# A change to a kernel

A Trainium2 kernel in raw Bass. Each change is traced through the code before it is run; then its result is given, and at the end why.

## The inputs

From the reference program:

~~~python
D_MODEL = 2048
BATCH = 1
SEQ = 256
DEPTH = 1
POOL_WINDOWS = (2, 4, 8, 16)
POOL_GROUPS = 4
POOL_WIDTH = D_MODEL // 2
POOL_GROUP_DIM = POOL_WIDTH // POOL_GROUPS
GLA_HEADS = 4
GLA_KEY_DIM = D_MODEL // 2
GLA_VALUE_DIM = D_MODEL
GLA_HEAD_K = GLA_KEY_DIM // GLA_HEADS
GLA_HEAD_V = GLA_VALUE_DIM // GLA_HEADS
GLA_GATE_RANK = 16
GLA_GATE_TAU = 16.0
GLA_CHUNK = 64
D_FF = -(-8 * D_MODEL // (3 * 256)) * 256
N_BRANCHES = 2
EPS = 1e-6
IN_SIZES = (POOL_WIDTH, GLA_KEY_DIM, GLA_KEY_DIM, GLA_VALUE_DIM, GLA_GATE_RANK, GLA_VALUE_DIM, N_BRANCHES * D_MODEL)
D_IN = sum(IN_SIZES)
DEPTH_2 = 2
MEM_TOKENS = 256
ROPE_THETA = 10000.0
Q_BLOCK = 128
MLA_HEADS = D_MODEL // 256
QK_NOPE_DIM = 128
QK_ROPE_DIM = 64
QK_HEAD_DIM = QK_NOPE_DIM + QK_ROPE_DIM
V_HEAD_DIM = 128
Q_LORA_RANK = D_MODEL // 4
KV_LORA_RANK = D_MODEL // 8
MLA_WIDTH = MLA_HEADS * V_HEAD_DIM
CONV_WIDTH = D_MODEL // 4
CONV_K = 3
MEM_HEADS = 4
MEM_HEAD_DIM = D_MODEL // 16
def setup_inputs(seed=0):
    out = dict(first_inputs(seed))
    for name, value in second_inputs(seed + 1).items():
        if name != "x":
            out[name + "_2"] = value
    return out
def setup_inputs(seed=0):
    import zlib
    import numpy as np
    out = dict(_drawn_inputs(seed))
    spreads = {}
    factors = {'b_branch_gates': 8.0,
     'q_norm_g_2': 8.0,
     'kv_norm_g_2': 8.0,
     'mem_norm_g_2': 8.0,
     'post_norm_g_2': 3.627}
    for name, (base, spread) in spreads.items():
        noise = np.random.default_rng([zlib.crc32(name.encode()), seed]).standard_normal(out[name].shape)
        drawn = base * np.exp(spread * noise) if base else spread * noise
        out[name] = __import__('jax').numpy.asarray(drawn.astype(out[name].dtype))
    for name, factor in factors.items():
        out[name] = (out[name] * factor).astype(out[name].dtype)
    return out
~~~

## The kernel

This version passes the check below. Parts that the changes do not touch are left out, as marked.

~~~python
from contextlib import ExitStack
import numpy as np
import concourse.bass as bass
from concourse import mybir
F32 = mybir.dt.float32
F32R = mybir.dt.float32r
I32 = mybir.dt.int32
ACT = mybir.ActivationFunctionType
ALU = mybir.AluOpType
AX = mybir.AxisListType
T = 256
DM = 2048
# ... lines 13 to 37 left out
def shape_constants():
# ... lines 39 to 54 left out
    for g, w in enumerate((2, 4, 8, 16)):
        for t in range(256):
            lo = max(t + 1 - w, 0)
# ... lines 58 to 67 left out
def weight_groups(a):
# ... lines 69 to 95 left out
    def down(part):
        c0, n = PARTS[part]
        rows = a["w_ffn_down"][0][c0 * 512:(c0 + n) * 512, :]
# ... lines 99 to 109 left out
    for l in range(2):
# ... lines 111 to 113 left out
        def uq(j):
# ... lines 115 to 144 left out
        self.first, self.end, self.evac, self.slabs, self.slab_at = {}, {}, {}, [], []
# ... lines 146 to 180 left out
SQ = counted([*((f"h{h}", 2) for h in range(4)), ("wo0", 2), ("wo1", 2), ("wo2", 2), ("wo3", 2),
              ("r0", 8), *((f"d{c}", 2) for c in range(4)), ("r1", 8),
              *((f"{n}0", 2) for n in ("ql", "kv")), *((f"o0{c}", 2) for c in range(4)), ("r2", 8),
              *((f"{n}1", 2) for n in ("ql", "kv")), *((f"o1{c}", 2) for c in range(4))])
# ... lines 185 to 188 left out
RP = counted([("tab", 21), *(x for l in range(2) for x in ((f"kv{l}", 7), *((f"uq{l}{j}", 6) for j in range(4))))])
BETWEEN = ("mv1", "mk1")
ADDS, TURNS = (4, 6, 8, 11), 9
# ... lines 192 to 204 stand in the diff
        self.engine, self.seen = engine, {}
    def wait_ge(self, sem, value):
        if self.seen.get(id(sem), 0) < value:
            self.seen[id(sem)] = value
            self.engine.wait_ge(sem, value)
class Memory:
    pass
def buffers(nc, ctx):
    m = Memory()
    base = 1152
    def at(name, shape, off, dt=F32):
        return nc.alloc_sbuf_tensor_at(name, shape, dt, offset=base + int(off * 1024))
    def halves(name, nk, off_h, off_l):
        return at(name + "h", [128, nk, T], off_h, F32R), at(name + "l", [128, nk, T], off_l, F32R)
    RA, RB, RC = 68, 100, 132
    m.pm = [ctx.enter_context(nc.psum_tensor(f"pm{i}", [128, 2, 512], F32)) for i in range(2)]
    m.pb = {i: ctx.enter_context(nc.psum_tensor(f"pb{i}", [128, 512], F32)) for i in (4, 5, 6, 7)}
# ... lines 222 to 280 left out
    m.fT = [halves("fT0", 12, RA, RA + 12), halves("fT1", 12, RC + 40, RC + 52)]
    m.BC2 = at("BC2", [128, DM], RA + 24)
# ... lines 283 to 286 left out
    m.yT = halves("yT", 16, RA, RA + 16)
    m.qlT = halves("qlT", 4, RA + 8, RA + 24)
    m.kvT = halves("kvT", 2, RA + 6, RA + 22)
    m.qT = [halves(f"qT{i}", 2, RC + 16 + 4 * i, RC + 18 + 4 * i) for i in range(2)]
    m.qTr = [halves(f"qTr{i}", 1, RC + 24 + 2 * i, RC + 25 + 2 * i) for i in range(2)]
# ... lines 292 to 294 left out
    m.vt = at("vt", [128, 2, 8, 128], RC + 36)
    m.gates = [at(f"gt{i}", [128, 2, 512], RC + 44 + 4 * i) for i in range(4)]
    m.S2 = [at(f"s2{i}", [128, 2, 512], RC + 60 + 4 * i) for i in range(2)]
# ... lines 298 to 304 stand in the diff
    m.rtmp = [at(f"rt{i}", [128, 2, 2, 32], 220 + 0.5 * i) for i in range(4)]
    m.cosT = at("cosT", [128, 2, 32], 222)
    m.sinT = at("sinT", [128, 2, 32], 222.25)
# ... lines 308 to 313 left out
    m.acts = {"hT": m.hT, "paT": m.paT, "mixT": m.mixT, "memT": m.memT, "x2T": m.x2T, "fT0": m.fT[0], "fT1": m.fT[1],
              "xT3": m.xT3, "qlT": m.qlT, "kvT": m.kvT, "yT": m.yT}
# ... lines 316 to 349 left out
    return next(i for i, (_, end) in enumerate(PIECES) if k < end)
def ready(p, act, k, layer):
    if act in ("hT", "x2T", "xT3"):
        n = {"hT": 0, "x2T": 0, "xT3": 16 * (layer + 1)}[act]
# ... lines 354 to 359 left out
        return "mem_l", k // 4 + 1 if act == "memT" else {"memA": 4, "memB": 20}[act] + k + 1
    if act in ("qlT", "kvT"):
        return act[:2] + "_l", (4 if act == "qlT" else 2) * layer + k + 1
# ... lines 363 to 369 stand in the diff
    x_in = a["x"].rearrange("b (h p) d -> p (b h) d", p=128)
    def load(j):
        g, kts, _ = p.slabs[j]
        r = m.raw[j % NRAW][:, 0:len(kts) * g.n].rearrange("p (k n) -> p k n", n=g.n)
        o = 0
        for ap, n in g.cols:
            if j >= NRAW:
                w.wait_ge(s["lo"], p.split[j - NRAW])
# ... lines 378 to 385 left out
    def memory_again(n):
        for c in range(4):
            yield p.first[MEM_FROM[n]] + MEM_LOADS[n][c]
            if n:
                w.wait_ge(s["mm"], p.end["mv1"])
                w.wait_ge(s["y_l"], 5)
# ... lines 392 to 405 left out
    def background():
# ... lines 407 to 418 left out
        for n in range(8):
# ... lines 420 to 425 left out
            else:
# ... lines 427 to 433 left out
                w.wait_ge(s["ev_d"], p.evac[f"g{'ab'[br]}{c - 1}"])
# ... lines 435 to 451 left out
            e.dma_start(m.X[:, :, part(c)], x_in[:, :, part(c)]).then_inc(s["d_x"], 16)
        yield p.end["d20"] + 1
        w.wait_ge(s["mm"], p.end["mv0"])
# ... lines 455 to 460 stand in the diff
            if l == 0:
                yield from memory_again(1)
    for j in range(NRAW):
# ... lines 464 to 466 left out
    e.dma_start(m.gain[:, 16:G_END], gains[:, 16:G_END]).then_inc(s["d_gain"], 16)
    e.dma_start(m.ident[:, :], cst[:, C_ID:C_ID + 128]).then_inc(s["d_id"], 16)
# ... lines 469 to 480 left out
    for half in range(2):
# ... lines 482 to 496 left out
        for half in range(2):
# ... lines 498 to 500 left out
        for half in range(2):
# ... lines 502 to 520 left out
    for half in range(2):
# ... lines 522 to 524 left out
def tensor_program(nc, s, m, p):
    e = nc.tensor
    w = Waits(e)
    pb, ident = m.pb, m.ident
    bank = {}
    def free(b):
        if b in bank:
            w.wait_ge(s[bank[b][0]], bank[b][1])
    def turn(b, j, src):
        w.wait_ge(s["d_id"], 16)
        for half in range(2):
            o = j * T + half * 128
            ins = e.transpose(pb[b][:, o:o + 128], src[half], ident[:, :])
        return ins
    def turn_pair(b, src, f0):
        for j in range(2):
            ins = turn(b, j, [src[:, half, (f0 + j) * 128:(f0 + j + 1) * 128] for half in range(2)])
        return ins
    def row_sums(at0, src, sem, value, done, stat):
# ... lines 544 to 547 left out
        for half in range(2):
            ins = e.matmul(pb[5][:, half:half + 1], src[:, half * 128:half * 128 + 128], m.ones, start=True, stop=True)
        ins.then_inc(s[done], 1)
        bank[5] = ("st_v", RS[stat])
    def pool(c):
        for i in range(2):
# ... lines 554 to 558 left out
            for f in range(2):
# ... lines 560 to 562 left out
                ins = e.matmul(pb[4 + i][:, o + 128:o + T], late, win[:, 1, 128:T], start=False, stop=True,
                               skip_group_check=True)
            ins.then_inc(s["pool_m"], 1)
        for i in range(2):
# ... lines 567 to 570 left out
            for f in range(2):
                o, cols = pb[4 + i][:, f * T:(f + 1) * T], slice(f * 128, (f + 1) * 128)
                for h in range(2):
# ... lines 574 to 576 left out
                    ins = e.matmul(o, wh[:, cols], dl, start=False, stop=(h == 1))
# ... lines 578 to 590 left out
    def head(h):
        V, E = m.HV[h], m.E
# ... lines 593 to 597 left out
        for half in range(2):
            for ft in range(2):
                c0, o = h * 256 + ft * 128, half * 256 + ft * 128
                ins = e.matmul(pb[4][:, o:o + 128], m.la[:, half, c0:c0 + 128], m.cM[:, half * 128:half * 128 + 128],
                               start=True, stop=True)
        ins.then_inc(s["sc_m"], 1)
        bank[4] = ("g_c", 2 * h + 1)
        for i in range(2):
# ... lines 606 to 608 left out
            for j in range(4):
                for ft in range(2):
                    ins = e.matmul(pb[4 + i][:, j * 128:j * 128 + 128], E[:, 4 * i + j, 0, ft, :], E[:, 4 * i + j, 1, ft, :],
# ... lines 612 to 617 left out
        for half, of in ((0, ((0, 0),)), (1, ((2, 0), (1, 1)))):
            for i, (block, rows) in enumerate(of):
                for n, (x, y) in enumerate(((0, 0), (0, 1), (1, 0))):
                    ins = e.matmul(pb[4 + half][:, :], m.ATS[x][:, block, :], V[y][:, rows, :], start=(i == 0 and n == 0),
                                   stop=(block < 2 and n == 2))
            ins.then_inc(s["av_m"], 1)
        bank[4], bank[5] = ("on_d", 2 * h + 1), ("on_d", 2 * h + 2)
# ... lines 625 to 647 left out
    def lat_turns(l, name, n, at0):
        S = m.S2[S2_OF[name]]
# ... lines 650 to 657 left out
    def attention(l, r, which):
        idx = 2 * (6 * l + r)
        if which == 0:
# ... lines 661 to 663 left out
            if r < 2:
# ... lines 665 to 667 left out
                for ln in range(2):
                    h = 2 * r + ln
                    for qh in range(2):
# ... lines 671 to 673 left out
                        ins = e.matmul(o, m.qmT[1][:, h, qs], m.mkS[0][:, h, :], start=False, stop=True)
                    ins.then_inc(s["sc"], 1)
            else:
# ... lines 677 to 681 left out
                for ln in range(2):
                    for qh in range(2):
# ... lines 684 to 688 left out
                        ins = e.matmul(o, m.qTr[j][ln][:, 0, qs], m.kpeT[1][:, 0, :], start=False, stop=True)
                    ins.then_inc(s["sc"], 1)
        if which == 1:
            for ln in range(2):
                free(6 + ln)
                w.wait_ge(s["ex"], 2 * (idx + ln) + 2)
                for kk in range(2):
                    ins = turn(6 + ln, kk, [m.P[ln][:, qh, kk * 128:kk * 128 + 128] for qh in range(2)])
                ins.then_inc(s["pt_t"], 1)
                bank[6 + ln] = ("pt_c", idx + ln + 1)
        if which == 2:
            for ln in range(2):
                h = 2 * r + ln if r < 2 else 2 * (r - 2) + ln
                w.wait_ge(s["pt_c"], idx + ln + 1)
                for qh in range(2):
                    for kk in range(2):
                        v = m.mv[l][:, kk, h * 128:h * 128 + 128] if r < 2 else m.vt[:, kk, h, :]
                        ins = e.matmul(pb[4 + ln][:, qh * 128:qh * 128 + 128], m.PT[ln][:, kk, qh * 128:qh * 128 + 128], v,
                                       start=(kk == 0), stop=(kk == 1))
                ins.then_inc(s["pv"], 1)
                bank[4 + ln] = ("ys", 2 * (idx + ln) + 2)
        if which == 3 and r == 5:
            for ln in range(2):
# ... lines 712 to 731 stand in the diff
        yield from lat_turns(l, "kv", 1, L + 39)
        yield L + 41
        free(7)
        w.wait_ge(s["rp"], RP[f"kv{l}"])
        turn(7, 0, [m.kpd[:, half, :] for half in range(2)]).then_inc(s["kp_t"], 1)
        bank[7] = ("kp_l", l + 1)
        for i in range(2):
            yield L + 50 + 2 * i
            free(6 + i)
            w.wait_ge(s["ev_a"], p.evac[f"qm{l}"])
            turn_pair(6 + i, m.S2[S2_OF["qm"]], 2 * i).then_inc(s["qm_t"], 1)
            bank[6 + i] = ("qm_l", 2 * l + i + 1)
        for r in range(2):
# ... lines 745 to 770 stand in the diff
            w.wait_ge(s["ev_d"], p.evac[f"xi{l}"])
            turn_pair(6 + i, m.S2[0], 2 * i).then_inc(s["u_t"], 1)
            bank[6 + i] = ("u_c", 2 * l + i + 1)
        for i in range(2):
            yield L + 186 + i
            free(6 + i)
            w.wait_ge(s["ev_d"], p.evac[f"gb{l}_"])
            turn_pair(6 + i, m.gates[2], 2 * i).then_inc(s["gb_t"], 1)
            bank[6 + i] = ("gbm", 2 * l + i + 1)
# ... lines 780 to 801 left out
    for i, g in enumerate(p.groups):
# ... lines 803 to 806 left out
        for k in g.kts:
# ... lines 808 to 811 left out
            if k == g.kts[0] and i >= 2:
                before = p.groups[i - 2]
# ... lines 814 to 832 left out
            if g.swap:
# ... lines 834 to 837 left out
                ins = e.matmul(o, hs, al[:, kk, :], start=False, stop=last)
            elif n == 0:
                for x, y, sem in ((ah, h, "hi"), (al, h, "hT_l"), (ah, l, "lo")):
                    w.wait_ge(s[sem], 1)
                    for half in range(2):
                        ins = e.matmul(acc[:, half, :], x[:, 0, half * 128:half * 128 + 128], y[:, c], start=(sem == "hi"),
                                       stop=False)
            elif g.name.startswith("ukv"):
# ... lines 846 to 851 left out
                for half in range(2):
# ... lines 853 to 855 left out
                    ins = e.matmul(o, al[:, kk, t], h[:, c], start=False, stop=last, skip_group_check=True)
            else:
                for half in range(1 if g.name == LAST else 2):
# ... lines 859 to 862 left out
                    ins = e.matmul(o, al[:, kk, t], h[:, c], start=False, stop=last)
# ... lines 864 to 879 left out
def scalar_program(nc, s, m, xT, lead, p):
# ... lines 881 to 897 left out
    def view(b, n=2):
        return m.pb[b][:, 0:n * T].rearrange("p (n t) -> p n t", t=T)
# ... lines 900 to 905 left out
        for half in range(2):
# ... lines 907 to 918 left out
    def taken(i, name, dst, func=ACT.Copy, scale=None, n=512):
        acc = m.pm[p.groups.index(p.g[name]) % 2]
        w.wait_ge(s["mm"], p.end[name])
        for half in range(2):
            e.activation(dst[:, half, 0:n], acc[:, half, 0:n], func, scale=m.rs[scale][:, half:half + 1]
                         ).then_inc(s["ev_a"], 1)
    def out_squares(name, key, c):
        acc = m.pm[p.groups.index(p.g[name]) % 2]
        w.wait_ge(s["mm"], p.end[name])
        for half in range(2):
            squares(acc[:, half, :], m.ssq[key][:, half * 4 + c:half * 4 + c + 1])
    def out_last(name, dst):
        acc = m.pm[p.groups.index(p.g[name]) % 2]
        for half in range(2):
            e.activation(dst[:, half, part(3)], acc[:, half, :], ACT.Copy).then_inc(s["ev_a"], 1)
    def attention(l, r, which):
        idx = 2 * (6 * l + r)
        if which == 0:
            for ln in range(2):
# ... lines 938 to 944 left out
                for qh in range(2):
                    e.activation(m.P[ln][:, qh, :], m.pb[4 + ln][:, qh * T:qh * T + T], ACT.Exp, bias=nb[:, qh:qh + 1],
                                 scale=scale, accum_out=ls[:, qh:qh + 1]).then_inc(s["ex"], 1)
        if which == 1 and r == 5:
            for ln in range(2):
# ... lines 950 to 982 stand in the diff
        w.wait_ge(s["mm"], p.end[name])
        w.wait_ge(s["sc"], 12 * l + 4)
        w.wait_ge(s["pv"], 12 * l + 4)
        if j >= 2:
            w.wait_ge(s["sc"], 12 * l + 2 * j + 2)
        e.activation(m.vt[:, :, 2 * j:2 * j + 2, :], acc[:, 1, :].rearrange("p (a h d) -> p a h d", a=2, h=2), ACT.Copy
                     ).then_inc(s["uk_c"], 1)
        e.activation(m.kT[j % 2][0][:, :, :], acc[:, 0, :].rearrange("p (n t) -> p n t", n=2), ACT.Copy
                     ).then_inc(s["uk_c"], 1)
    def gate_taken(l, g):
        w.wait_ge(s["rstd"], RS[f"r{l + 1}"])
        if l:
            w.wait_ge(s["ys"], 24)
            w.wait_ge(s["gb_t"], 2)
            w.wait_ge(s["mk_t"], 4)
        taken(0, f"gt{l}{g}", m.gates[g], ACT.Silu, f"r{l + 1}")
    def memory_high(n, c):
        yield p.first[MEM_FROM[n]] + MEM_SPLITS[n][c]
        if n:
            w.wait_ge(s["ys"], 24)
            w.wait_ge(s["gb_t"], 2)
# ... lines 1004 to 1015 left out
        for half in range(2):
            squares(m.X[:, half, part(c)], m.ssq[f"r{r}"][:, half * 4 + c:half * 4 + c + 1])
    def layer(l):
        L = p.first[f"ql{l}"]
# ... lines 1020 to 1028 left out
        if l:
            for i in range(2):
                yield L + 10 + 2 * i
                w.wait_ge(s["mem_l"], 36)
                w.wait_ge(s["mk_t"], 2 + i + 1)
                e.activation(m.mkT[1][:, 2 * i:2 * i + 2, :], view(6 + i), ACT.Copy).then_inc(s["mk_c"], 1)
        yield p.end[f"ql{l}"]
        w.wait_ge(s["mem_l"], 20 + 16 * l)
# ... lines 1037 to 1043 stand in the diff
            squares(m.S2[0][:, half, :], m.ssq[f"ql{l}"][:, half:half + 1])
        for i in range(2):
            yield L + 20 + i
            w.wait_ge(s["ql_t"], 2 * l + i + 1)
            high_gain(6 + i, m.qlT[0], 2 * i, f"q{l}", 2 * i, "ql_h")
        yield p.end[f"kv{l}"]
        taken(0, f"kv{l}", m.S2[1], scale=f"r{r}", n=320)
        for half in range(2):
            w.wait_ge(s["ev_a"], p.evac[f"kv{l}"])
            squares(m.S2[1][:, half, 0:256], m.ssq[f"kv{l}"][:, half:half + 1])
        yield L + 37
        w.wait_ge(s["rstd"], RS[f"kv{l}"])
        for half in range(2):
            e.activation(m.S2[1][:, half, 0:256], m.S2[1][:, half, 0:256], ACT.Copy, scale=m.rs[f"kv{l}"][:, half:half + 1]
                         ).then_inc(s["kv_s"], 1)
        yield L + 40
        w.wait_ge(s["kv_t"], l + 1)
        high_gain(6, m.kvT[0], 0, f"kv{l}", 0, "kv_h")
        w.wait_ge(s["mk_c"], 2 * l + 2)
        e.activation(m.mkS[0][:, :, :], m.mkT[l][:, :, :], ACT.Copy).then_inc(s["mk_h"], 1)
# ... lines 1064 to 1067 left out
        e.activation(m.kpeT[0][:, :, :], view(7, 1), ACT.Copy).then_inc(s["kp_c"], 1)
# ... lines 1069 to 1071 left out
        taken(0, f"qm{l}", m.S2[0], scale=f"r{r}")
        for i in range(2):
            yield L + 51 + 2 * i
            w.wait_ge(s["qm_t"], 2 * l + i + 1)
            e.activation(m.qmT[0][:, 2 * i:2 * i + 2, :], view(6 + i), ACT.Copy).then_inc(s["qm_c"], 1)
# ... lines 1077 to 1080 left out
        yield p.end[f"uq{l}0"]
        uq_taken(l, 0)
        yield L + ROUNDS[0][3] + 1
# ... lines 1084 to 1092 stand in the diff
        gate_taken(l, 0)
        yield p.end[f"uq{l}1"]
# ... lines 1095 to 1104 stand in the diff
            if rr < 4:
                yield p.end[f"gt{l}{rr - 1}"]
# ... lines 1107 to 1113 stand in the diff
            attention(l, rr, 1)
            if rr < 4:
                yield p.end[f"uq{l}{rr}"]
                uq_taken(l, rr)
# ... lines 1118 to 1129 stand in the diff
            w.wait_ge(s["pv"], 12 * l + 4)
            e.activation(m.uT[l][:, 2 * i:2 * i + 2, :], view(6 + i), ACT.Copy).then_inc(s["u_c"], 1)
        for i in range(2):
            yield L + 187 + i
            w.wait_ge(s["mm"], p.end[f"uq{l}3"])
            w.wait_ge(s["gbm"], 2 * l + i + 1)
            e.activation(m.yT[0][:, 8 + 2 * i:10 + 2 * i, :], m.cT[l][:, 2 * i:2 * i + 2, :], ACT.Copy
                         ).then_inc(s["c_h"], 1)
# ... lines 1138 to 1153 left out
    def background():
        for k in range(16):
            yield k - 1 if k < 2 else k // 2
            w.wait_ge(s[f"d_t{piece(k)}"], 16)
            e.activation(m.hT[0][:, k, :], m.xT[:, k, :], ACT.Copy, scale=m.lead[:, k:k + 1]).then_inc(s["hT_h"], 1)
# ... lines 1159 to 1193 left out
        for h in range(4):
# ... lines 1195 to 1214 left out
            G = m.pb[4][:, :].rearrange("p (h f t) -> p h f t", h=2, f=2)
# ... lines 1216 to 1242 left out
        for c in range(4):
            for br in range(2):
                yield p.end[f"g{'ab'[br]}{c}"] + 2
                G = m.ring[2 * (c % 2) + br]
# ... lines 1247 to 1351 left out
def vector_program(nc, s, m, p):
# ... lines 1353 to 1355 left out
    def view(b, n=2):
        return m.pb[b][:, 0:n * T].rearrange("p (n t) -> p n t", t=T)
    def turn(src, at0, sem, written, value):
        yield at0
        w.wait_ge(s[written], value)
        for row in range(4):
            of = src[32 * row:32 * row + 32, :, :].rearrange("p h (k r c) -> p h k r c", r=4, c=32)
            for r in range(4):
                if r % 2 == 0:
                    yield at0 + 2 * row + r // 2
                to = m.turned[32 * r:32 * r + 32, :, :].rearrange("p k (h a t) -> p h k a t", h=2, a=4)
                ins = e.transpose(to[:, :, :, row, :], of[:, :, :, r, :])
        ins.then_inc(s[sem], 1)
# ... lines 1369 to 1371 left out
    def low_across(h):
        w.wait_ge(s["d_gain"], 16)
        for k in range(4):
            w.wait_ge(s["oT_h"], 4 * h + k + 1)
            for half in range(2):
                hi, lo = (x[:, k, half * 128:half * 128 + 128].rearrange("p (a t) -> p a t", a=4) for x in m.oT[h])
                ins = e.scalar_tensor_tensor(lo, m.across[:, :, k, half, :], m.gcol("gla", k), hi.bitcast(F32), ALU.mult,
# ... lines 1379 to 1384 left out
    def low(b, dst, k0, n, after, value, sem):
        w.wait_ge(s[after], value)
        e.tensor_tensor(dst[1][:, k0:k0 + n, :], view(b, n), dst[0][:, k0:k0 + n, :].bitcast(F32), ALU.subtract
                        ).then_inc(s[sem], 1)
# ... lines 1389 to 1428 left out
        for half in range(2):
            e.tensor_tensor(dst[:, half, part(c)], acc[:, half, :], bc[:, part(c)], ALU.mult).then_inc(s["ev_d"], 1)
    def add(r, tag, src, cs):
        for half in range(2):
            e.scalar_tensor_tensor(m.X[:, half, cs], src[:, half, cs], m.rs[tag][:, half:half + 1], m.X[:, half, cs],
                                   ALU.mult, ALU.add).then_inc(s["xr"], 1)
    def last_halves():
# ... lines 1436 to 1442 left out
        for half in range(2):
# ... lines 1444 to 1449 left out
            w.wait_ge(s["ev_d"], p.evac[LAST] - 1 + half)
# ... lines 1451 to 1456 left out
    def residual(l, tag, src, before):
        r, F = l + 1, p.first[BETWEEN[l]]
        for c in range(4):
# ... lines 1460 to 1464 left out
            w.wait_ge(s[before[0]], before[1])
# ... lines 1466 to 1472 left out
        variance(f"r{r}", DM, SQ[f"r{r}"])
    def memory_low(n, c):
        yield p.first[MEM_FROM[n]] + MEM_SPLITS[n][c] + 1
# ... lines 1476 to 1482 stand in the diff
            w.wait_ge(s["mem_h"], 16 * n + 4 + 4 * c + k + 1)
            e.scalar_tensor_tensor(piece[1][:, c % 2 * 4 + k, :], m.memS[n][c % 2][:, k, :], m.gcol("mem1", 4 * c + k),
                                   piece[0][:, c % 2 * 4 + k, :].bitcast(F32), ALU.mult, ALU.subtract
                                   ).then_inc(s["mem_l"], 1)
    def rope(src, dst, heads, first):
# ... lines 1488 to 1494 left out
        w.wait_ge(s["rp"], first)
        e.tensor_tensor(v[0], x1, cb, ALU.mult).then_inc(s["rp"], 1)
        e.tensor_tensor(v[1], x2, sb, ALU.mult).then_inc(s["rp"], 1)
        e.tensor_tensor(v[2], x2, cb, ALU.mult).then_inc(s["rp"], 1)
        e.tensor_tensor(v[3], x1, sb, ALU.mult).then_inc(s["rp"], 1)
        w.wait_ge(s["rp"], first + 2)
        e.tensor_tensor(d1, v[0], v[1], ALU.subtract).then_inc(s["rp"], 1)
        w.wait_ge(s["rp"], first + 4)
        e.tensor_tensor(d2, v[2], v[3], ALU.add).then_inc(s["rp"], 1)
    def rope_tables():
        n = [0]
        def step(fn, *args):
            if n[0]:
                w.wait_ge(s["rp"], n[0])
            fn(*args).then_inc(s["rp"], 1)
            n[0] += 1
        an, q, qh, r = (m.rtmp[i][:, 0, :, :] for i in range(4))
# ... lines 1512 to 1536 left out
    def attention(l, r, which):
        idx = 2 * (6 * l + r)
        scale = 128.0 ** -0.5 if r < 2 else 192.0 ** -0.5
        for ln in range(2):
            n = idx + ln
            mx, nb, ls, rl = m.lane[ln]
            if which == 0:
                w.wait_ge(s["sc"], n + 1)
                e.tensor_reduce(mx, m.pb[4 + ln][:, :].rearrange("p (a k) -> p a k", a=2), AX.X, ALU.max
# ... lines 1546 to 1548 left out
            if which == 1:
                w.wait_ge(s["ex"], 2 * n + 2)
                e.reciprocal(rl, ls).then_inc(s["rl"], 1)
            if which == 2:
                w.wait_ge(s["pt_t"], n + 1)
                e.tensor_copy(m.PT[ln][:, :, :], m.pb[6 + ln][:, :].rearrange("p (k t) -> p k t", k=2)
                              ).then_inc(s["pt_c"], 1)
            if which == 3:
                h = 2 * r + ln if r < 2 else 2 * (r - 2) + ln
                g = 3 if r < 2 else h // 4
                w.wait_ge(s["pv"], n + 1)
# ... lines 1560 to 1605 stand in the diff
        variance(f"ql{l}", 512, SQ[f"ql{l}"], False)
        for i in range(2):
            yield L + 20 + i
            low_gain(6 + i, m.qlT, 2 * i, f"q{l}", 2 * i, "ql_h", 4 * l + 2 * i + 2, "ql_l")
        yield p.end[f"kv{l}"]
        variance(f"kv{l}", 256, SQ[f"kv{l}"], False)
        kp = m.S2[1][:, :, 256:320].rearrange("p h (o d) -> p h o d", o=1)
        kd = m.kpd[:, :, 0:64].rearrange("p h (o d) -> p h o d", o=1)
        w.wait_ge(s["ev_a"], p.evac[f"kv{l}"])
        if l:
            w.wait_ge(s["sc"], 12)
        rope((kp[:, :, :, 0:32], kp[:, :, :, 32:64]), (kd[:, :, :, 0:32], kd[:, :, :, 32:64]), 1, RP[f"kv{l}"] - 7)
        w.wait_ge(s["rp"], RP[f"kv{l}"] - 1)
        e.tensor_copy(m.kpd[:, :, 64:128], m.kpd[:, :, 0:64]).then_inc(s["rp"], 1)
        yield L + 40
        low_gain(6, m.kvT, 0, f"kv{l}", 0, "kv_h", 2 * l + 2, "kv_l")
        w.wait_ge(s["mk_h"], l + 1)
        e.tensor_tensor(m.mkS[1][:, :, :], m.mkT[l][:, :, :], m.mkS[0][:, :, :].bitcast(F32), ALU.subtract
                        ).then_inc(s["mk_l"], 1)
        yield L + 42
        low(7, m.kpeT, 0, 1, "kp_c", l + 1, "kp_l")
        for i in range(2):
            yield L + 51 + 2 * i
            low(6 + i, m.qmT, 2 * i, 2, "qm_c", 2 * l + i + 1, "qm_l")
        for r in range(6):
# ... lines 1631 to 1648 stand in the diff
            if r == 5:
                yield p.end[f"xi{l}"]
                acc = banks(f"xi{l}")
                w.wait_ge(s["mm"], p.end[f"xi{l}"])
                w.wait_ge(s["ev_a"], p.evac[f"gc{l}"])
                for half in range(2):
                    e.scalar_tensor_tensor(m.S2[0][:, half, :], acc[:, half, :], m.rs[f"r{l + 1}"][:, half:half + 1],
                                           m.S2[0][:, half, :], ALU.mult, ALU.mult).then_inc(s["ev_d"], 1)
            yield four + 1
            attention(l, r, 4)
# ... lines 1659 to 1675 stand in the diff
            n = 20 * l + 5 * ft
            c0, c1, c2 = (m.gcol(f"conv{l}", 4 * i + ft) for i in range(3))
            u, v = m.uT[l][:, ft, :], m.cT[l][:, ft, :]
            w.wait_ge(s["u_c"], 2 * l + 2)
            e.tensor_scalar(v, u, c1, None, ALU.mult).then_inc(s["cv_d"], 1)
            w.wait_ge(s["cv_d"], n + 1)
            before, after = (strided(m.uT[l], ft * T + o, (d, 2), (1, 127)) for o, d in ((1, 127), (0, 129)))
            of_before, of_after = (strided(m.cT[l], ft * T + o, (d, 2), (1, 127)) for o, d in ((0, 129), (1, 127)))
            e.scalar_tensor_tensor(of_before, before, c0, of_before, ALU.mult, ALU.add).then_inc(s["cv_d"], 1)
            w.wait_ge(s["cv_d"], n + 2)
            e.scalar_tensor_tensor(of_after, after, c2, of_after, ALU.mult, ALU.add).then_inc(s["cv_d"], 1)
            w.wait_ge(s["cv_d"], n + 3)
            e.scalar_tensor_tensor(v[:, 0:1], u[:, 128:129], c2, v[:, 0:1], ALU.mult, ALU.add).then_inc(s["cv_d"], 1)
            e.scalar_tensor_tensor(v[:, 128:129], u[:, 0:1], c0, v[:, 128:129], ALU.mult, ALU.add).then_inc(s["cv_d"], 1)
# ... lines 1690 to 1692 left out
        w.wait_ge(s["ev_a"], p.evac[f"gt{l}2"])
        for half in range(2):
            e.scalar_tensor_tensor(m.gates[2][:, half, :], acc[:, half, :], m.rs[f"r{l + 1}"][:, half:half + 1],
                                   m.gates[2][:, half, :], ALU.mult, ALU.mult).then_inc(s["ev_d"], 1)
        for i in range(2):
            yield L + 187 + i
            cv = m.cT[l][:, 2 * i:2 * i + 2, :]
            w.wait_ge(s["gb_t"], 2 * l + i + 1)
            w.wait_ge(s["cv_d"], 20 * l + 20)
            e.tensor_tensor(cv, view(6 + i), cv, ALU.mult).then_inc(s["gbm"], 1)
            w.wait_ge(s["c_h"], 2 * l + i + 1)
# ... lines 1704 to 1730 left out
    def head(h):
        at0 = p.end[f"v{h}"]
        E, AT, G = m.E, m.AT, m.G
# ... lines 1734 to 1738 left out
        for half in range(2):
# ... lines 1740 to 1742 left out
        for n, (l, mm) in enumerate(WORKED):
# ... lines 1744 to 1755 left out
            if l != 6:
                to = strided(G, 256 + mm - 1, (257, 2), (2 * mm, 128 // mm), (0, mm))
# ... lines 1758 to 1763 left out
        for n, (l, mm) in enumerate(WORKED):
# ... lines 1765 to 1768 left out
            if l == 7:
                keys, queries = m.HK[h][:, 1, :, :], m.HQ[h][:, 1, :, :]
                ke, qe = E[:, 7, 0, :, :], E[:, 7, 1, :, :]
            else:
                keys, queries = woven(m.HK[h], 0, mm), woven(m.HQ[h], 0, mm)
# ... lines 1774 to 1797 left out
        for half in range(2):
# ... lines 1799 to 1813 left out
        for half in range(2):
# ... lines 1815 to 1838 left out
    def decay():
        for i in range(4):
# ... lines 1841 to 1845 left out
            lo, tm = m.la[:, half, part(c)], m.latmp[:, i, :]
# ... lines 1847 to 1853 left out
        for i in range(4):
            yield DECAY[3] + 6 + i
            lo = m.la[:, i // 2, part(i % 2)]
            w.wait_ge(s["la_a"], 4 + i + 1)
            e.tensor_tensor(lo, lo, m.latmp[:, i, :], ALU.subtract).then_inc(s["la_d"], 1)
    def background():
# ... lines 1860 to 1949 left out
        for q, (c0, n) in enumerate(PARTS):
            for c in range(c0, c0 + n):
                yield p.end[f"fu{c}"]
                acc, S = banks(f"fu{c}"), m.FST[c % 2]
# ... lines 1954 to 2007 left out
            e.tensor_tensor(l[:, 0:n], r[:, 0:n], h[:, 0:n].bitcast(F32), ALU.subtract).then_inc(s["lo"], 1)
# ... lines 2009 to 2071 left out
~~~

## The check

Each version is built for the chip and then run in the instruction-level simulator with its race detector on. The run must end, and the outputs must be finite and agree with the reference within bounds. A version can fail by a data race, a semaphore race, a deadlock, NaN or inf, wrong values, a read of memory that it has not written, or a refusal by the build. The simulator fills memory that was never written with NaN and refuses most reads of bytes that still belong to an earlier tile. The race detector takes semaphore waits and drains, with what follows from them, as order. Queue order serves between TensorE's matmuls and transposes, except in the row-tile case below; on another engine it does not order a compute instruction's write after an earlier compute instruction's read, whatever the distance. It also counts as data races, when nothing orders them, two engines on one PSUM bank and 32-partition quadrant, reads included; two matmuls from different row tiles of one tiling mode into one bank and quadrant; and two Pool instructions in which different Q7 cores both read or both write the same 16 partitions, the cores being counted from each operand's start partition. A wait on an engine's compute instruction covers its earlier compute instructions. Most reads of SBUF or PSUM bytes last written under another tensor's name are refused, padding included.

## Change 1, to the kernel above

~~~diff
--- before.py
+++ after.py
@@ -192,13 +192,13 @@
 MEM_FROM, MEM_LOADS, MEM_SPLITS = ("d30", "o00"), ((-16, -15, 6, 10), (4, 5, 14, 20)), ((1, 5, 12, 16), (8, 12, 20, 26))
 ROUNDS = ((56, 60, 63, 69), (70, 74, 77, 81), (96, 100, 103, 107), (118, 122, 125, 129), (140, 144, 147, 151),
           (158, 162, 165, 169))
-UQ_N, UQ_R = (71, 91, 113, 135), (79, 95, 117, 139)
-RESULTS = ((1, 4, 12, 80, 100), (3, 4, 0, 128, 148), (4, 2, 4, 151, 164))
+RESULTS = ((1, 4, 12, 80, 100), (3, 4, 0, 135, 160), (4, 2, 4, 163, 173))
+QUERIES = ((0,), (1, 2, 3), ())
 S2_OF = {"ql": 0, "kv": 1, "qm": 0, "uq0": 0, "uq1": 0, "uq2": 0, "uq3": 0, "gc": 0}
 SEMAPHORES = """mm hi lo ev_a ev_d nh sq st_r st_v rstd scl sq0 warm xsq xrd xss msq mrd mss hT_h hT_l pool_m wp_h wp_l dT_h dT paT_h paT_l gu g_h la_m la_d la_a zq zo d_zq d_zo
 qk_c sc_m g_c sd sc_e e_m lev_m dg v_h at_d a_h av_m on_d oT_h oT_l sig mix_d mx_r mix_t mix_h mix_l mem_h mem_l rp rp_a xr xt_t
 xt_h xt_l mk_t mk_c f_t f_h f_l fs_d sc mx ex rl pt_t pt_c pv ys yq yt_t y_h y_l ql_t ql_h ql_l kv_t kv_h kv_l kp_t kp_c qm_t
-qm_c qm_l mk_h mk_l kp_l uq_t uq_c uq_l uqr_t uqr_c uqr_l kv_s uk_c u_t u_c cv_d gb_t gbm c_h c_l half d_id d_t0 d_t1 d_t2 d_t3 d_t4 d_t5 d_t6 d_gain d_pm d_wp d_wgu d_bg
+qm_c qm_l mk_h mk_l kp_l uz uzr d_uq uq_c uq_l uqr_c uqr_l kv_s uk_c u_t u_c cv_d gb_t gbm c_h c_l half d_id d_t0 d_t1 d_t2 d_t3 d_t4 d_t5 d_t6 d_gain d_pm d_wp d_wgu d_bg
 d_cm d_bi0 d_bi1 d_bc d_pos d_m0 d_m1 d_m2 d_m3 d_x d_out""".split() + [f"raw{i}" for i in range(NRAW)]
 class Waits:
     def __init__(self, engine):
@@ -298,7 +298,10 @@
     m.P = [at("P0", [128, 2, T], 4.5), at("P1", [128, 2, T], 6.5)]
     m.PT = [at("PT0", [128, 2, T], 8.5), at("PT1", [128, 2, T], 216)]
     m.yS = at("yS", [128, 4, 2, 128], RC + 64)
+    m.yS4 = at("yS4", [128, 2, 2, 128], 2.5)
     m.yR = [at(f"yR{l}", [128, 4, T], (208, 200)[l]) for l in range(2)]
+    m.uqZ = at("uqZ", [128, 4, 3, 2, 32], RA)
+    m.uqR = at("uqR", [128, 4, 3, 2, 32], RA + 16)
     m.kpeT = halves("kpeT", 1, 10.5, 218)
     m.kpd = at("kpd", [128, 2, 128], 218)
     m.rope_o = at("rope_o", [128, 2, 128], 219)
@@ -363,7 +366,7 @@
     if k in (8, 9, 10, 11):
         return "c_l", 2 * layer + (k - 8) // 2 + 1
     r, ln = ((k - 12) // 2, k % 2) if k >= 12 else (2 + k // 2, k % 2)
-    return "y_l", 5 * layer + (r // 2 + 1 if r < 5 else 4 + ln)
+    return "y_l", 5 * layer + (r // 2 + 1 if r < 4 else 5 if r == 4 else 3 + ln)
 def sync_program(nc, s, m, a, cst, cpool, gains, out, p):
     e = nc.sync
     w = Waits(e)
@@ -455,6 +458,17 @@
         spread(m.BC2, a["norm_ffn_post"])
         yield from memory_again(0)
         for l in range(2):
+            for j in range(4):
+                for n in range(16):
+                    if n % 2 == 0:
+                        yield p.end[f"uq{l}{j}"] + 5 + n // 2
+                    w.wait_ge(s["uz"], 4 * l + j + 1)
+                    w.wait_ge(s["uzr"], 4 * l + j + 1)
+                    w.wait_ge(s["uq_l"], 4 * l + j)
+                    w.wait_ge(s["uqr_l"], 2 * (4 * l + j))
+                    a_, c = n // 4, n % 4
+                    e.dma_start(m.uqR[32 * c:32 * c + 32, a_, :, :, :], m.uqZ[32 * a_:32 * a_ + 32, c, :, :, :]
+                                ).then_inc(s["d_uq"], 16)
             yield p.first[f"ql{l}"] + ROUNDS[5][2] + 2
             w.wait_ge(s["pv"], 12 * l + 12)
             spread(m.BC3, a["post_norm_g_2"][l:l + 1, :])
@@ -712,20 +726,7 @@
                 free(6 + ln)
                 w.wait_ge(s["ys"], 2 * (idx + ln) + 2)
                 turn(6 + ln, 0, [m.P[ln][:, qh, 0:128] for qh in range(2)]).then_inc(s["yt_t"], 1)
-                bank[6 + ln] = ("y_l", 5 * l + 4 + ln)
-    def uq_turn(l, j):
-        S = m.S2[S2_OF[f"uq{j}"]]
-        free(6)
-        w.wait_ge(s["ev_a"], p.evac[f"uq{l}{j}"])
-        for f in range(2):
-            ins = turn(6, f, [S[:, half, f * 192:f * 192 + 128] for half in range(2)])
-        ins.then_inc(s["uq_t"], 1)
-        bank[6] = ("uq_l", 4 * l + j + 1)
-    def uqr_turn(l, j):
-        free(7)
-        w.wait_ge(s["rp"], RP[f"uq{l}{j}"])
-        turn(7, 0, [m.rope_o[:, half, :] for half in range(2)]).then_inc(s["uqr_t"], 1)
-        bank[7] = ("uqr_l", 2 * (4 * l + j + 1))
+                bank[6 + ln] = ("y_l", 5 * l + 3 + ln)
     def layer(l):
         L = p.first[f"ql{l}"]
         yield from lat_turns(l, "ql", 2, L + 19)
@@ -745,26 +746,10 @@
             for which in range(4):
                 yield L + ROUNDS[r][which]
                 attention(l, r, which)
-                if r == 1 and which == 0:
-                    yield L + UQ_N[0]
-                    uq_turn(l, 0)
-                if r == 1 and which == 2:
-                    yield L + UQ_R[0]
-                    uqr_turn(l, 0)
-        yield L + UQ_N[1]
-        uq_turn(l, 1)
-        yield L + UQ_R[1]
-        uqr_turn(l, 1)
         for r in range(2, 6):
             for which in range(4):
                 yield L + ROUNDS[r][which]
                 attention(l, r, which)
-            if r < 4:
-                yield L + UQ_N[r]
-                uq_turn(l, r)
-            if r < 4:
-                yield L + UQ_R[r]
-                uqr_turn(l, r)
         for i in range(2):
             yield L + 171 + 2 * i
             free(6 + i)
@@ -950,33 +935,37 @@
                 w.wait_ge(s["mm"], p.end[f"ukv{l}3"])
                 w.wait_ge(s["yt_t"], 2 * l + ln + 1)
                 e.activation(m.yT[0][:, 6 + ln:7 + ln, :], view(6 + ln, 1), ACT.Copy).then_inc(s["y_h"], 1)
+    def queries(l, js):
+        for j in js:
+            yield p.end[f"uq{l}{j}"] + 21
+            uq_copy(l, j)
+            uqr_copy(l, j)
     def results():
         for l in range(2):
             for u, (_, n, k0, _, split) in enumerate(RESULTS):
+                yield from queries(l, QUERIES[u])
                 yield p.first[f"ql{l}"] + split
                 w.wait_ge(s["yq"], 3 * l + u + 1)
                 e.activation(m.yT[0][:, k0:k0 + n, :], m.yR[l][:, 0:n, :], ACT.Copy).then_inc(s["y_h"], 1)
     def uq_taken(l, j):
         key = f"uq{j}"
-        before = {"uq0": ("qm_t", 2 * l + 2), "uq1": ("uq_t", 4 * l + 1), "uq2": ("uq_t", 4 * l + 2),
-                  "uq3": ("uq_t", 4 * l + 3)}[key]
-        roped = {"uq0": f"kv{l}", "uq1": f"uq{l}0", "uq2": f"uq{l}1", "uq3": f"uq{l}2"}[key]
+        before = ("uz", 4 * l + j) if j else ("qm_t", 2 * l + 2)
+        roped = f"uq{l}{j - 1}" if j else f"kv{l}"
         w.wait_ge(s["rstd"], RS[f"ql{l}"])
         w.wait_ge(s[before[0]], before[1])
         w.wait_ge(s["rp"], RP[roped])
         taken(0, f"uq{l}{j}", m.S2[S2_OF[key]], scale=f"ql{l}", n=384)
     def uq_copy(l, j):
-        w.wait_ge(s["uq_t"], 4 * l + j + 1)
+        w.wait_ge(s["d_uq"], 256 * (4 * l + j + 1))
         if j >= 2:
             w.wait_ge(s["sc"], 12 * l + 2 * j + 2)
-        e.activation(m.qT[j % 2][0][:, :, :], view(6), ACT.Copy).then_inc(s["uq_c"], 1)
+        e.activation(m.qT[j % 2][0][:, :, :].rearrange("p f (h a t) -> p f h a t", h=2, a=4),
+                     m.uqR[:, :, 0:2, :, :].rearrange("p a f h t -> p f h a t"), ACT.Copy).then_inc(s["uq_c"], 1)
     def uqr_copy(l, j):
-        w.wait_ge(s["uqr_t"], 4 * l + j + 1)
-        if j >= 2:
-            w.wait_ge(s["sc"], 12 * l + 2 * j + 2)
         for ln in range(2):
             rows = slice(64 * ln, 64 * ln + 64)
-            e.activation(m.qTr[j % 2][ln][rows, 0, :], m.pb[7][rows, 0:T], ACT.Copy).then_inc(s["uqr_c"], 1)
+            e.activation(m.qTr[j % 2][ln][rows, 0, :].rearrange("p (h a t) -> p h a t", h=2, a=4),
+                         m.uqR[rows, :, 2, :, :].rearrange("p a h t -> p h a t"), ACT.Copy).then_inc(s["uqr_c"], 1)
     def ukv_taken(l, j):
         name = f"ukv{l}{j}"
         acc = m.pm[p.groups.index(p.g[name]) % 2]
@@ -1037,7 +1026,7 @@
         w.wait_ge(s["rstd"], RS[f"r{r}"])
         if l:
             w.wait_ge(s["u_t"], 2)
-            w.wait_ge(s["uq_t"], 4)
+            w.wait_ge(s["uz"], 4)
         taken(0, f"ql{l}", m.S2[0], scale=f"r{r}")
         for half in range(2):
             w.wait_ge(s["ev_a"], p.evac[f"ql{l}"])
@@ -1084,9 +1073,6 @@
         attention(l, 0, 1)
         yield L + ROUNDS[1][0] + 2
         attention(l, 1, 0)
-        uq_copy(l, 0)
-        yield L + UQ_R[0] + 1
-        uqr_copy(l, 0)
         yield L + ROUNDS[1][3] + 1
         attention(l, 1, 1)
         yield p.end[f"gt{l}0"]
@@ -1095,10 +1081,6 @@
         uq_taken(l, 1)
         yield p.end[f"ukv{l}0"]
         ukv_taken(l, 0)
-        yield L + UQ_N[1] + 1
-        uq_copy(l, 1)
-        yield L + UQ_R[1] + 1
-        uqr_copy(l, 1)
         for rr in range(2, 6):
             yield L + ROUNDS[rr][0] + 2
             attention(l, rr, 0)
@@ -1107,7 +1089,7 @@
                 gate_taken(l, rr - 1)
             if rr == 4:
                 yield p.end[f"gc{l}"]
-                w.wait_ge(s["uq_t"], 4 * l + 4)
+                w.wait_ge(s["uz"], 4 * l + 4)
                 w.wait_ge(s["rp"], RP[f"uq{l}3"])
                 taken(0, f"gc{l}", m.S2[0], scale=f"r{r}")
             yield L + ROUNDS[rr][3] + 1
@@ -1118,12 +1100,6 @@
             if rr < 5:
                 yield p.end[f"ukv{l}{rr - 1}"]
                 ukv_taken(l, rr - 1)
-            if rr < 4:
-                yield L + UQ_N[rr] + 1
-                uq_copy(l, rr)
-            if rr < 4:
-                yield L + UQ_R[rr] + 1
-                uqr_copy(l, rr)
         for i in range(2):
             yield L + 172 + 2 * i
             w.wait_ge(s["u_t"], 2 * l + i + 1)
@@ -1476,7 +1452,7 @@
         piece = (m.memA, m.memB)[n][c // 2]
         if n:
             w.wait_ge(s["u_t"], 2)
-            w.wait_ge(s["uq_t"], 4)
+            w.wait_ge(s["uz"], 4)
             w.wait_ge(s["c_h"], 2)
             w.wait_ge(s["c_l"], 2)
         for k in range(4):
@@ -1560,46 +1536,70 @@
                 w.wait_ge(s["rl"], n + 1)
                 w.wait_ge(s["ev_a"], p.evac[f"gt{l}{g}"])
                 w.wait_ge(s["kv_t"], l + 1)
-                w.wait_ge(s["yq"], 3 * l + r // 2)
+                w.wait_ge(s["yq"], 3 * l + (r > 1))
                 for qh in range(2):
-                    y = m.P[ln][:, qh, 0:128] if r == 5 else m.yS[:, 2 * (r % 2) + ln, qh, :]
+                    y = m.P[ln][:, qh, 0:128] if r == 5 else (m.yS4 if r == 4 else m.yS)[:, 2 * (r % 2) + ln, qh, :]
                     e.scalar_tensor_tensor(y, m.pb[4 + ln][:, qh * 128:qh * 128 + 128], rl[:, qh:qh + 1],
                                            m.gates[g][:, qh, (h % 4) * 128:(h % 4) * 128 + 128], ALU.mult, ALU.mult
                                            ).then_inc(s["ys"], 1)
             if which == 4 and r == 5:
-                low(6 + ln, m.yT, 6 + ln, 1, "y_h", 5 * l + 4 + ln, "y_l")
+                low(6 + ln, m.yT, 6 + ln, 1, "y_h", 5 * l + 3 + ln, "y_l")
+    def queries(l, js):
+        for j in js:
+            yield p.end[f"uq{l}{j}"] + 23
+            uq_low(l, j)
+            uqr_low(l, j)
     def results():
         for l in range(2):
             L = p.first[f"ql{l}"]
             for u, (r, n, k0, at0, split) in enumerate(RESULTS):
+                if u == 1:
+                    yield from queries(l, (1, 2))
                 for i in range(16):
+                    if u == 0 and i == 12:
+                        yield from queries(l, (0,))
                     yield L + at0 + (i if n == 4 else i // 2)
                     w.wait_ge(s["ys"], 4 * (6 * l + r + 1))
                     w.wait_ge(s["y_l"], 5 * l + u)
                     a, c = i // 4, i % 4
                     to = m.yR[l][32 * c:32 * c + 32, 0:n, :].rearrange("p n (h a t) -> p n h a t", h=2, a=4)
-                    ins = e.transpose(to[:, :, :, a, :], m.yS[32 * a:32 * a + 32, 0:n, :, 32 * c:32 * c + 32])
+                    ins = e.transpose(to[:, :, :, a, :], (m.yS4 if u == 2 else m.yS)[32 * a:32 * a + 32, 0:n, :, 32 * c:32 * c + 32])
                 ins.then_inc(s["yq"], 1)
+                if u == 1:
+                    yield from queries(l, (3,))
                 yield L + split + 2
-                w.wait_ge(s["y_h"], 5 * l + u + 1)
+                w.wait_ge(s["y_h"], 5 * l + (1, 2, 5)[u])
                 e.tensor_tensor(m.yT[1][:, k0:k0 + n, :], m.yR[l][:, 0:n, :], m.yT[0][:, k0:k0 + n, :].bitcast(F32),
                                 ALU.subtract).then_inc(s["y_l"], 1)
     def uq_low(l, j):
-        low(6, m.qT[j % 2], 0, 2, "uq_c", 4 * l + j + 1, "uq_l")
+        q = m.qT[j % 2]
+        w.wait_ge(s["uq_c"], 4 * l + j + 1)
+        hi, lo = (x[:, :, :].rearrange("p f (h a t) -> p f h a t", h=2, a=4) for x in q)
+        e.tensor_tensor(lo, m.uqR[:, :, 0:2, :, :].rearrange("p a f h t -> p f h a t"), hi.bitcast(F32), ALU.subtract
+                        ).then_inc(s["uq_l"], 1)
     def uqr_low(l, j):
         for ln in range(2):
             rows, other = slice(64 * ln, 64 * ln + 64), slice(64 - 64 * ln, 128 - 64 * ln)
             q = m.qTr[j % 2][ln]
             w.wait_ge(s["uqr_c"], 2 * (4 * l + j) + ln + 1)
-            e.tensor_tensor(q[other, 0, :], m.pb[7][rows, 0:T], q[rows, 0, :].bitcast(F32), ALU.subtract
+            lo, hi = (q[x, 0, :].rearrange("p (h a t) -> p h a t", h=2, a=4) for x in (other, rows))
+            e.tensor_tensor(lo, m.uqR[rows, :, 2, :, :].rearrange("p a h t -> p h a t"), hi.bitcast(F32), ALU.subtract
                             ).then_inc(s["uqr_l"], 1)
     def uq_rope(l, j):
         S = m.S2[S2_OF[f"uq{j}"]][:, :, 0:384].rearrange("p a (h d) -> p a h d", h=2)
         O = m.rope_o[:, :, :].rearrange("p a (h d) -> p a h d", h=2)
         w.wait_ge(s["ev_a"], p.evac[f"uq{l}{j}"])
+        w.wait_ge(s["kv_t"], l + 1)
         if l or j:
-            w.wait_ge(s["uqr_t"], 4 * l + j)
+            w.wait_ge(s["d_uq"], 256 * (4 * l + j))
+            w.wait_ge(s["uzr"], 4 * l + j)
+        e.transpose(m.uqZ[:, :, 0:2, :, :].rearrange("p r f h t -> p f h r t"),
+                    m.S2[0][:, :, 0:384].rearrange("p h (f d) -> p f h d", f=2)[:, :, :, 0:128]
+                    .rearrange("p f h (r c) -> p f h r c", c=32)).then_inc(s["uz"], 1)
         rope((S[:, :, :, 128:160], S[:, :, :, 160:192]), (O[:, :, :, 0:32], O[:, :, :, 32:64]), 2, RP[f"uq{l}{j}"] - 6)
+        w.wait_ge(s["rp"], RP[f"uq{l}{j}"])
+        e.transpose(m.uqZ[:, :, 2, :, :].rearrange("p r h t -> p h r t"),
+                    m.rope_o[:, :, :].rearrange("p h (r c) -> p h r c", c=32)).then_inc(s["uzr"], 1)
     def layer(l):
         L = p.first[f"ql{l}"]
         yield p.end[f"ql{l}"]
@@ -1631,18 +1631,12 @@
             one, two, three, four = (L + x for x in ROUNDS[r])
             yield one + 1
             attention(l, r, 0)
-            if r == 1:
-                yield L + UQ_N[0] + 1
-                uq_low(l, 0)
             yield one + 4
             attention(l, r, 1)
             yield two + 1
             attention(l, r, 2)
             yield three + 2
             attention(l, r, 3)
-            if r == 1:
-                yield L + UQ_R[0] + 1
-                uqr_low(l, 0)
             if r == 0:
                 yield p.end[f"uq{l}0"]
                 uq_rope(l, 0)
@@ -1659,17 +1653,12 @@
             if 1 <= r <= 3:
                 yield p.end[f"uq{l}{r}"]
                 uq_rope(l, r)
-                yield L + UQ_N[r] + 1
-                uq_low(l, r)
             if 1 <= r <= 4:
                 yield p.end[f"ukv{l}{r - 1}"] + 1
                 w.wait_ge(s["uk_c"], 2 * (4 * l + r))
                 k, acc = m.kT[(r - 1) % 2], banks(f"ukv{l}{r - 1}")
                 e.tensor_tensor(k[1][:, :, :], acc[:, 0, :].rearrange("p (n t) -> p n t", n=2), k[0][:, :, :].bitcast(F32),
                                 ALU.subtract).then_inc(s["ev_d"], 1)
-            if 1 <= r <= 3:
-                yield L + UQ_R[r] + 1
-                uqr_low(l, r)
         for ft in range(4):
             if ft % 2 == 0:
                 yield L + 175 + ft
~~~

### Trace

1. The hunks in order.
- Constants: `RESULTS` times move. `UQ_N`/`UQ_R` go and `QUERIES` comes. Semaphores `uq_t`, `uqr_t` go; `uz`, `uzr`, `d_uq` come.
- Buffers: `yS4` at 2.5 (2 KiB), `uqZ` at RA and `uqR` at RA+16 (3 KiB each).
- `ready`: new `y_l` numbers for r=4 and r=5.
- Sync: 16 DMAs per (l, j), `uqZ` to `uqR`.
- Tensor: the turns of uq through pb6 and pb7 go; bank `y_l` becomes 5l+3+ln.
- Scalar: `queries`, `uq_taken`, `uq_copy`, `uqr_copy`, and waits on `uz`.
- Vector: `memory_low`, `yq` wait, `yS4`, `low` numbers, `queries`, `results`, `uq_low`, `uqr_low`, `uq_rope`.

2. Is the data movement right? The first vector transpose takes S2[0] as (f, h, r, c), with f stride 192, h stride 512, r stride 32. The Trainium skill's Vector engine page says each 32×32 block is transposed on its own. So `uqZ[32q+c, r, f, h, t]` = S[32q+t, h, 192f+32r+c]. The DMA puts `uqZ[32a_.., c]` into `uqR[32c.., a_]`, so `uqR[32c+c', a, f, h, t]` = S[32a+t, h, 192f+32c+c']. Partition is the feature and token is 128h+32a+t. The copy `p a f h t -> p f h a t` into `h=2, a=4` gives that token order. For n=0, 5, 15 the pairs (a_, c) are (0,0), (1,1), (3,3), and all 16 pairs occur. `rope_o` goes to slot 2 likewise, and rows 0-63 and 64-127 are the two heads. Values agree.

3. Are all read bytes written under their names? `uqZ` slots 0:2 come from the first transpose and slot 2 from the second, on all partitions. The DMA moves all three slots after both `uz` and `uzr` reach 4l+j+1. `uqR` is then fully written. Closed.

4. Operand legality. Does the four-free-dim view fit? In `uqR` as (f, h, a, t) the steps are 64, 32, 192, 1; f and h combine to (32, 4), leaving three free dims. The S2 view combines r and c and also leaves three. The contiguous `qT` view collapses to one. Whether the builder combines them is not printed, so a small doubt remains. `uqr_low` has two SBUF inputs, both on `rows`, hence the same start quadrant; the output starts at 64 or 0. None touches PSUM.

5. Group ends relative to L. Sixteen k for full groups, four for uq and two for ukv fit the old times 71, 91, 113, 135: uq ends are about 67, 87, 109, 131, ukv3 about 151, xi about 167. From those ends, DMAs are issued at about 72-79, 92-99, 114-121, 136-143; scalar copies at about 88, 108, 130, 152; vector lows at about 90, 110, 132, 154. Rounds 2-5 start on TensorE at 96, 118, 140, 158. Each low precedes its round.

6. Deadlock? Vector `uq_rope(1)` at 87 waits `d_uq` 256, issued by 79. Sync at 92 waits `uq_l` 1 from vector 90, which waits `uq_c` 1 from scalar 88, which waits the DMAs of 79. For j=3: sync 136 waits `uq_l` 3 from vector 132; scalar 152 waits `d_uq` 1024; vector 154; TensorE 158. Vector `uq_rope(3)` at 131 waits `d_uq` 768, whose DMAs at 114-121 need `uq_l` 2 and `uqr_l` 4 from 110, and `uz` 3 and `uzr` 3 from `uq_rope(2)` before them. In `results`, `queries(l, (0,))` falls between i=11 at 91 and i=12 at 92, still before sync 92. Every wait traced here points to an earlier position. The sync loop ends at 143, before its 167 step. No cycle.

7. Can `d_uq` be met by other increments? Sixteen DMAs give 256. The batch of j+1 needs `uq_l` 4l+j+1, hence `uq_c`, hence a scalar wait already passed at 256(4l+j+1). The vector wait for 256(4l+j) precedes `uz` 4l+j+1, so the next batch is not in flight. Every wait is a full total, as the DMA page requires. Closed.

8. `uqZ` reuse: vector writes slots 0:2 after waiting `d_uq` 256(4l+j), so the DMA has read them. For j=0, l=1, it overlays yT[0] k 0-2; `ev_a` of uq10 follows scalar's wait on `mm`, which covers TensorE's reads and, through its `y_l` waits, vector's reads. `rope_o` is rewritten after the `uzr` wait 4l+j. `S2[0]` is rewritten after `uz` 4l+j and `rp`, and `gc`, `ql1` and `memory_low` wait `uz` too.

9. `uqR` reuse: the DMA waits `uq_l` 4l+j and `uqr_l` 2(4l+j). These cover vector reads and, through `uq_c`/`uqr_c`, scalar reads.

10. At the end, yT[0][0:4] overlays `uqZ`. Scalar writes it after its own `d_uq` 256(4l+4). yT[1][0:4] overlays `uqR`, which vector read in `uq_low(l,3)` and `uqr_low(l,3)`. Does anything order the vector write after those vector reads? The wait `y_h` 5l+2 covers scalar's own work, and vector's reads only through what scalar had waited for. But `attention(l,5,0)` at L+159 waits `sc` 12l+11 and 12l+12, and TensorE's round 5 consumes both low parts before that. Its waits on `uq_l` and `uqr_l` are in omitted lines; the old form needed them for the same operands. The write is at L+162, after 159. Closed on that footing.

11. `kvT` at RA+6 and RA+22 and `qlT` at RA+8 and RA+24 do not touch RA..RA+3 or RA+16..RA+19.

12. `qT` reuse: `uq_copy` for j=2 waits `sc` 12l+6 and for j=3 12l+8, the rounds that read that slot. `uqr_copy` follows it on the same engine, so the dropped wait is still held. In layer 1, j=0, scalar has already seen TensorE through `mm` of uq10.

13. `y_h` and `y_l` numbers: scalar produces k 12-15 at 100 (1), k 0-3 at 160 (2), k 6 and 7 at 170 (3, 4), k 4-5 at 173 (5). Vector produces the lows at 102, 162, 170, 175 in the same order, since xi ends before 170. The waits (1, 2, 5), 5l+3+ln and `ready` match. TensorE at 171 frees banks on `y_l` 5l+3, not on the late fifth.

14. `yS`: rounds 2 and 3 wait `yq` 3l+1, after the transposes of rounds 0 and 1. Round 4 writes `yS4`, so u=1 may still read `yS` until 150. Layer 1 waits `yq` 3 at its first write and 4 at round 4, covering the layer 0 read of `yS4`. `yR` is rewritten for u=2 after `y_l` 5l+2. `yS4` occupies 2.5-4.5, ending where P0 starts; who held 2.5-4.5 before is in lines left out.

15. Removed TensorE turns: pb6 and pb7 now pass from `qm_l` to `pt_c` entries in `bank`, and `free` still waits on the last reader. The paired scalar and vector reads are gone too.

16. The riskiest access is the vector write of yT[1][0:4] over `uqR`, closed by `attention(l,5,0)` waiting `sc`. Behind it stand the unprinted owner of 2.5-4.5 and the dimension count of the new views. No printed line shows a fault, so the forecast is a pass.

Verdict before the run: it passes the check (chance of passing: 77 in 100).

### Result

The version passed the check. It also gave the right result on a Trainium2 chip.

## Why change 1 passed

A near version deadlocked:

~~~text
DeadlockException: Deadlock detected!
simulate(): machine quiescent with 18 timeline(s) still parked — deadlock:
  core 0 I-10894: parked on SemWait { wait: SyncWait { sync_type: semaphore, id: 202, ant_name: Some("uq_l"), wait_mode: sem_ge_imm, wait_value: Some(2), wait_reg: None }, receive_overhead_ns: 12 }
  core 0 I-16544: parked on SemWait { wait: SyncWait { sync_type: semaphore, id: 173, ant_name: Some("mx"), wait_mode: sem_ge_imm, wait_value: Some(14), wait_reg: None }, receive_overhead_ns: 4 }
[cut]
~~~

From that version to this one (the hunks that bear on the fault; 5 others are left out):

~~~diff
--- before.py
+++ after.py
@@ -1553,5 +1554,9 @@
             L = p.first[f"ql{l}"]
             for u, (r, n, k0, at0, split) in enumerate(RESULTS):
+                if u == 1:
+                    yield from queries(l, (1, 2))
                 for i in range(16):
+                    if u == 0 and i == 12:
+                        yield from queries(l, (0,))
                     yield L + at0 + (i if n == 4 else i // 2)
                     w.wait_ge(s["ys"], 4 * (6 * l + r + 1))
@@ -1559,9 +1564,10 @@
                     a, c = i // 4, i % 4
                     to = m.yR[l][32 * c:32 * c + 32, 0:n, :].rearrange("p n (h a t) -> p n h a t", h=2, a=4)
-                    ins = e.transpose(to[:, :, :, a, :], m.yS[32 * a:32 * a + 32, 0:n, :, 32 * c:32 * c + 32])
+                    ins = e.transpose(to[:, :, :, a, :], (m.yS4 if u == 2 else m.yS)[32 * a:32 * a + 32, 0:n, :, 32 * c:32 * c + 32])
                 ins.then_inc(s["yq"], 1)
-                yield from queries(l, QUERIES[u])
+                if u == 1:
+                    yield from queries(l, (3,))
                 yield L + split + 2
-                w.wait_ge(s["y_h"], 5 * l + u + 1)
+                w.wait_ge(s["y_h"], 5 * l + (1, 2, 5)[u])
                 e.tensor_tensor(m.yT[1][:, k0:k0 + n, :], m.yR[l][:, 0:n, :], m.yT[0][:, k0:k0 + n, :].bitcast(F32),
                                 ALU.subtract).then_inc(s["y_l"], 1)
~~~

The riskiest place is the order of the vector stream. `uq_low(l, j)` must be emitted before any vector instruction that needs the scores of round j+2, because those scores need `uq_l`. By the trace's offsets, round 3 starts on TensorE at L+118 and `attention(l, 3, 0)` on vector at L+119, which waits `sc`. The passing code runs `yield from queries(l, (1, 2))` when `u == 1`, ahead of the transposes, so j=1 lands near 110.

The near version called `queries(l, QUERIES[u])` after each transpose loop. A generator cannot go back: its j=1 low followed the transposes of rounds 2 and 3 (at 128 to 143 if its `RESULTS`, which is not printed, kept the old times), behind the round 3 wait. The low raises `uq_l` to 2, so the stream could not reach it.

The message shows I-10894 parked on `uq_l` 2 and I-16544 on `mx` 14. Their engines are not printed. The first is likely TensorE's round 3 or sync's third batch, the second likely scalar waiting for round 3's maximum. For j=0 the old place, after 95, still preceded 97.

Moving the transposes to 135 to 150 would make round 4's write at 149 wait for them; `yS4` and `3 * l + (r > 1)` remove that wait. The deciding rule, in-order streams with blocking waits, comes from the code and the message.

The trace in hindsight. The forecast was right. Step 6 decided it, with step 5's times: it placed each low before the waits that need it, with j=1 at 110 and `queries(l, (0,))` between 91 and 92. Steps 13 and 14 recounted the `y_l` order and the `yS4` split that this placement requires. Step 5's group ends and step 10's TensorE waits on `uq_l` and `uqr_l` rest on left-out lines. The pass settles in the simulator the doubts about the earlier owner of 2.5 to 4.5 and about the dimensions of the new views, and the build accepted those views. Steps 6 and 14 did not say what a later placement of `queries` would break.

To carry over. When work is moved into a generator merged by position, check that every item it emits comes before the same engine's first wait that depends on it, since an earlier yield in that generator can push a smaller position late.
